# A change to a kernel

A Trainium2 kernel in raw Bass. Each change is traced through the code before it is run; then its result is given, and at the end why.

## The inputs

From the reference program:

~~~python
D_MODEL = 1024
BATCH = 1
SEQ = 256
DEPTH = 2
NORM_EPS = 1e-6
ROPE_THETA = 500000.0
A_HEADS = 4
A_HEAD_DIM = 64
A_WIDTH = A_HEADS * A_HEAD_DIM
A_DECAY_LORA = 64
A_ICLR_LORA = 64
A_GATE_LORA = 160
A_GN_EPS = 64e-5
A_SIZES = (A_WIDTH, A_WIDTH, A_WIDTH, A_DECAY_LORA, A_ICLR_LORA, A_GATE_LORA)
A_PROJ = sum(A_SIZES)
B_HEADS = 4
B_HEAD_DIM = 64
B_WIDTH = B_HEADS * B_HEAD_DIM
B_ROT_DIM = B_HEAD_DIM // 4
B_PATTERNS = ((128, 1), (512, 4), (2048, 16))
B_BLOCK = 128
B_PROJ = 3 * B_WIDTH
C_HEADS = 4
C_NOPE_DIM = 128
C_ROPE_DIM = 64
C_V_DIM = 128
C_Q_LORA = 256
C_KV_LORA = 128
C_WIDTH = C_HEADS * C_V_DIM
C_Q_BLOCK = 128
C_PROJ = C_Q_LORA + C_KV_LORA + C_ROPE_DIM
MIX_WIDTH = A_WIDTH + B_WIDTH + C_WIDTH
P_TOTAL = A_PROJ + B_PROJ + C_PROJ
D_FF = ((8 * D_MODEL + 767) // 768) * 256
HEAD_DIM = 64
MEM_HEADS = 4
MEM_WIDTH = MEM_HEADS * HEAD_DIM
SB_HEADS = (D_MODEL - MEM_WIDTH) // (2 * HEAD_DIM)
MOBA_HEADS = SB_HEADS
SB_WIDTH = SB_HEADS * HEAD_DIM
def setup_inputs(seed=0):
    out = dict(first_inputs(seed))
    for name, value in second_inputs(seed + 1).items():
        if name != "x":
            out[name + "_2"] = value
    return out
def setup_inputs(seed=0):
    import zlib
    import numpy as np
    out = dict(_drawn_inputs(seed))
    spreads = {}
    factors = {'attn_norm_g': 2.669,
     'a_decay_up': 5.286,
     'a_k_k': 7.391,
     'a_k_a': 5.259,
     'a_ln_w': 6.452,
     'a_ln_b': 5.55,
     'c_q_norm_g': 8.0,
     'c_kv_norm_g': 8.0,
     'final_norm_g': 2.668,
     'norm_g_2': 5.115,
     'mem_norm_g_2': 8.0,
     'final_norm_g_2': 2.797}
    for name, (base, spread) in spreads.items():
        noise = np.random.default_rng([zlib.crc32(name.encode()), seed]).standard_normal(out[name].shape)
        drawn = base * np.exp(spread * noise) if base else spread * noise
        out[name] = __import__('jax').numpy.asarray(drawn.astype(out[name].dtype))
    for name, factor in factors.items():
        out[name] = (out[name] * factor).astype(out[name].dtype)
    return out
~~~

## The kernel

This version passes the check below. Parts that the changes do not touch are left out, as marked.

~~~python
import math
from contextlib import ExitStack
import numpy as np
import concourse.bass as bass
from concourse import mybir
fp32 = mybir.dt.float32
f32r = mybir.dt.float32r
i32 = mybir.dt.int32
ALU = mybir.AluOpType
ACT = mybir.ActivationFunctionType
AX = mybir.AxisListType
T, D, DEPTH, P = 256, 1024, 2, 128
NT = T // P
KT = D // P
# ... lines 15 to 28 left out
MIXED = [T_WA, T_XG, T_MISC] + list(range(T_K, T_V + 2))
# ... lines 30 to 32 left out
S_SBQ, S_SBK, S_MBQ, S_MBK, S_MEQ, S_GATE = 0, 3, 6, 9, 12, 14
# ... lines 34 to 46 left out
_columns("both", [("ident", 128), ("blk", 128), ("ones", 128), ("rotb", 128), ("causal", 256), ("zero", 1), ("one", 1),
# ... lines 48 to 50 left out
_columns("second", [("sbneg", 384), ("sbbias", 384), ("trisb", 128), ("cos2", 256), ("sin2", 256)])
def constants():
# ... lines 53 to 95 left out
    put("sbbias", np.where(past, 0.0, NEG))
    put("trisb", row >= col)
    inv = np.float32(THETA) ** (-np.arange(8, dtype=np.float32) * np.float32(2.0) / np.float32(16))
    ch = p % HD
# ... lines 100 to 107 left out
class Chain:
    def __init__(self, eng, sem, own):
        self.eng, self.sem, self.own, self.count = eng, sem, own, {}
    def post(self, ins, name=None):
        name = name or self.own
        self.count[name] = self.count.get(name, 0) + 1
        ins.then_inc(self.sem(name), 1)
# ... lines 115 to 117 left out
    def __call__(self, ins, name=None):
        self.post(ins, name)
        self.sync(name)
class Stream:
# ... lines 122 to 126 left out
    def load(self, sp, i, src):
# ... lines 128 to 130 left out
        sp.dma_start(self.raw[i % self.RAW], src).then_inc(self.chunk_in[i % self.RAW], 16)
# ... lines 132 to 141 left out
    def hi_part(self, raw, split):
        return self.nc.scalar.activation(split[0], raw, ACT.Copy)
# ... lines 144 to 150 left out
class PieceStream(Stream):
# ... lines 152 to 157 left out
    def split_hi(self, act, i, p):
# ... lines 159 to 164 left out
        self.nc.scalar.activation(hi, self.piece(self.raw[i % self.RAW], p), ACT.Copy).then_inc(self.hi_ready, 1)
# ... lines 166 to 173 left out
class Ahead:
    def __init__(self, K, st, n, raw, split):
        self.K, self.st, self.n, self.raw, self.split = K, st, n, raw, split
    def load(self, sp, src):
        st = self.st
        for x in range(2):
# ... lines 180 to 183 left out
            sp.dma_start(self.raw[x], src[x]).then_inc(self.K.sem("ahead_in"), 16)
# ... lines 185 to 199 left out
class Kernel:
# ... lines 201 to 215 left out
        self.cst_sb = {"both": self.sb("consts_both", [P, WIDTH["both"]])}
        self.banks = [ctx.enter_context(nc.psum_tensor(f"bank{i}", [P, 512], fp32)) for i in range(8)]
    def sb(self, name, shape, dt=fp32, c=None):
        return (c or self.ctx).enter_context(self.nc.sbuf_tensor(name, shape, dt))
    def sem(self, name):
        if name not in self.sems:
            self.sems[name] = self.ctx.enter_context(self.nc.semaphore(name))
        return self.sems[name]
    def cst(self, name):
        array, at, w = CONSTS[name]
        return self.cst_sb[array][:, at:at + w]
    def clear(self):
        with self.nc.Block() as block:
            @block.sync
            def _(sp):
                numbers = [s.num for s in self.sems.values()]
                sp.sem_clear(range(min(numbers), max(numbers) + 1))
    def norm_transpose(self, pe, tag, src, b=0):
        for k in range(KT):
            for t in range(NT):
                at = (k % 2) * T + t * P
                last = self.nc.tensor.transpose(self.banks[b + k // 2][:, at:at + P],
                                                src[:, t, k * P:(k + 1) * P], self.cst("ident"))
            if k % 2:
                last.then_inc(self.sem(tag + "transposed"), 1)
    def norm_hi(self, act, tag, g, HI, b=0):
        for k in range(KT):
            if k % 2 == 0:
                act.wait_ge(self.sem(tag + "transposed"), k // 2 + 1)
            self.nc.scalar.activation(HI[:, k, :], self.banks[b + k // 2][:, (k % 2) * T:(k % 2 + 1) * T],
                                      ACT.Identity, bias=self.cst("zero"),
                                      scale=g[:, k:k + 1]).then_inc(self.sem(tag + "h_hi"), 1)
# ... lines 248 to 254 left out
    def rms(self, act, tag, src, scratch, n=0):
        for t in range(NT):
            self.nc.scalar.activation(scratch, src[:, t, :], ACT.Square, bias=self.cst("zero"),
                                      accum_out=self.SS[:, n + t:n + t + 1]).then_inc(self.sem(tag + "squares"), 1)
            act.wait_ge(self.sem(tag + "squares"), t + 1)
        self.nc.scalar.activation(self.RS[:, n:n + NT], self.SS[:, n:n + NT], ACT.Sqrt, scale=1.0 / D,
                                  bias=self.cst("eps")).then_inc(self.sem(tag + "rms"), 1)
    def rms_inverse(self, dve, tag, n=0):
        dve.wait_ge(self.sem(tag + "rms"), 1)
        RS = self.RS[:, n:n + NT]
# ... lines 265 to 278 left out
    def mm_channel(self, pe, st, i, bank, HI, LO, tag=None):
# ... lines 280 to 312 left out
class Attention:
    def __init__(self, K, c, tag, groups, bank):
        self.K, self.groups = K, groups
        self.banks = K.banks[bank:bank + 4]
# ... lines 317 to 330 left out
    def softmax_max(self, dve, ch, g, kt, scale, bias, ts=range(NT)):
        V, nh = self.K.nc.vector, self.groups[g]
        for t in ts:
            n, i = kt[t], nh // 2
            by = scale if isinstance(scale, float) else scale[:, t:t + 1]
            dve.wait_ge(self.K.sem("scores"), NT * g + t + 1)
            for b in range(2):
                src = self.banks[(2 if t == 0 else 0) + b][:, 0:i * n].rearrange("p (i n) -> p i n", i=i)
                dst = self.PRS[g][:, t, b:nh:2, 0:n]
                if bias is None:
                    ch.post(V.tensor_scalar(dst, src, by, None, ALU.mult))
                else:
                    row = bias[t].rearrange("p (i n) -> p i n", i=1).to_broadcast([P, i, n])
                    ch.post(V.scalar_tensor_tensor(dst, src, by, row, ALU.mult, ALU.add))
# ... lines 345 to 347 left out
    def softmax_exp(self, act, g, kt, ts=range(NT)):
        for t in ts:
            act.wait_ge(self.K.sem("maxes"), NT * g + t + 1)
            for x in range(self.groups[g]):
                pr = self.PRS[g][:, t, x, 0:kt[t]]
                last = self.K.nc.scalar.activation(pr, pr, ACT.Exp, bias=self.NM[:, t, x:x + 1],
                                                   accum_out=self.SU[:, t, x:x + 1])
            last.then_inc(self.K.sem("exps"), 1)
    def softmax_div(self, dve, ch, g, kt, ts=range(NT)):
        V, nh = self.K.nc.vector, self.groups[g]
# ... lines 358 to 377 left out
    def copy_T(self, act, g, kt):
        w = kt[0] + kt[1]
        for x in range(self.groups[g]):
            act.wait_ge(self.K.sem("probs_T"), self.before(g) + x + 1)
            self.K.nc.scalar.activation(self.PRT[:, x, 0:w], self.banks[x][:, 0:w],
                                        ACT.Copy).then_inc(self.K.sem("probs_T_sb"), 1)
# ... lines 384 to 392 left out
def block_setup(K):
    nc, io, sem, RT = K.nc, K.io, K.sem, K.RT
    V = nc.vector
    with ExitStack() as c:
# ... lines 397 to 399 left out
        with nc.Block() as block:
            @block.sync
            def _(sp):
                sp.dma_start(POSI[:, :], io["positions"]).then_inc(sem("pos_in"), 16)
                sp.dma_start(K.cst_sb["both"][:, :], io["consts_both"]).then_inc(sem("consts_in"), 16)
                sp.dma_start(K.X[:, :, :], io["x"].rearrange("b (t p) d -> p (b t) d", p=P)).then_inc(sem("x_in"), 16)
                sp.dma_start(K.PRM[:, :], io["prm"][0]).then_inc(sem("prm_in"), 16)
                ahead.load(sp, [io["w_mix1"][0, i] for i in range(2)])
                sp.wait_ge(sem("x_in"), 16)
                sp.wait_ge(sem("prm_in"), 16)
            @block.vector
            def _(dve):
                ch = Chain(dve, sem, "dve_step")
                dve.wait_ge(sem("pos_in"), 16)
                dve.wait_ge(sem("consts_in"), 16)
                ch(V.tensor_copy(pos[:, :], POSI[:, :]))
                c1 = 6.28125
                c2 = float(np.float32(int((2 * math.pi - c1) * 2 ** 21) / 2 ** 21))
                c3 = 2 * math.pi - c1 - c2
                magic = 1.5 * 2.0 ** 23
                pi = float(np.nextafter(np.float32(math.pi), np.float32(0)))
                for f in range(2):
                    ch(V.tensor_scalar(ang[:, :], pos[:, :], K.cst("freq")[:, f:f + 1], None, ALU.mult))
                    ch(V.tensor_scalar(turns[:, :], ang[:, :], 1.0 / (2 * math.pi), None, ALU.mult))
                    ch(V.tensor_scalar(turns[:, :], turns[:, :], magic, None, ALU.add))
                    ch(V.tensor_scalar(turns[:, :], turns[:, :], -magic, None, ALU.add))
                    for part in (c1, c2, c3):
                        ch(V.scalar_tensor_tensor(ang[:, :], turns[:, :], -part, ang[:, :], ALU.mult, ALU.add))
                    ch(V.tensor_scalar(RT[:, 2 * f + 1, :], ang[:, :], pi, -pi, ALU.min, ALU.max))
                    ch(V.tensor_scalar(r[:, :], ang[:, :], math.pi / 2, None, ALU.add))
                    ch(V.tensor_scalar(turns[:, :], r[:, :], pi, -2 * math.pi, ALU.is_gt, ALU.mult))
                    ch(V.tensor_tensor(r[:, :], r[:, :], turns[:, :], ALU.add))
                    ch(V.tensor_scalar(RT[:, 2 * f, :], r[:, :], pi, -pi, ALU.min, ALU.max), "angles")
                ahead.split_lo(dve)
            @block.scalar
            def _(act):
                ahead.split_hi(act)
                act.wait_ge(sem("angles"), 2)
                act.wait_ge(sem("consts_in"), 16)
                nc.scalar.activation(RT[:, :, :], RT[:, :, :], ACT.Sin, bias=K.cst("zero")).then_inc(sem("tables"), 1)
                act.wait_ge(sem("tables"), 1)
        K.clear()
def block_mix1(K, layer):
    nc, io, sem, cst, banks = K.nc, K.io, K.sem, K.cst, K.banks
    V, S, TE, G = nc.vector, nc.scalar, nc.tensor, nc.gpsimd
    HI, LO, RT = K.HI, K.LO, K.RT
    with ExitStack() as c:
# ... lines 447 to 450 left out
        PRM = K.PRM
# ... lines 452 to 455 left out
        PJ = K.sb("proj", [P, N_PT, T], c=c)
# ... lines 457 to 460 left out
        HALF = K.sb("half_prm", [P, 4], c=c)
# ... lines 462 to 472 left out
        KD, BD, BON = two(flat(11)), two(flat(12)), two(flat(3))
# ... lines 474 to 505 left out
        def rope(src, rot, f, dst, ch, name):
            ch.post(V.tensor_tensor(R1[:, :, :], src, RT[:, 2 * f:2 * f + 1, :].to_broadcast([P, 2, T]), ALU.mult))
            ch(V.tensor_tensor(R2[:, :, :], two(rot), RT[:, 2 * f + 1:2 * f + 2, :].to_broadcast([P, 2, T]), ALU.mult))
            ch(V.tensor_tensor(dst, R1[:, :, :], R2[:, :, :], ALU.add), name)
        def rope_one(src, rot, f, dst, ch, name):
            ch.post(V.tensor_tensor(R1[:, 0, :], src, RT[:, 2 * f, :], ALU.mult))
            ch(V.tensor_tensor(R2[:, 0, :], rot, RT[:, 2 * f + 1, :], ALU.mult))
            ch(V.tensor_tensor(dst, R1[:, 0, :], R2[:, 0, :], ALU.add), name)
# ... lines 514 to 517 left out
        def mix_shift(act, q):
# ... lines 519 to 523 left out
            for x, t in enumerate(mixed_tiles(q)):
                S.activation(SHF[:, x, 1:T + 1], PJ[:, t, :], ACT.Identity, bias=cst("zero"),
                             scale=prm(Q_MU, MIXED.index(t))).then_inc(sem("shifted"), 1)
        def mix_add(dve, q):
            dve.wait_ge(sem("shifted"), mixed_up_to(q))
            for x, t in enumerate(mixed_tiles(q)):
                m = MIXED.index(t)
                V.scalar_tensor_tensor(PJ[:, t, :], PJ[:, t, :], MU1[:, m:m + 1], SHF[:, x, 0:T], ALU.mult,
                                       ALU.add).then_inc(sem("mixed"), 1)
# ... lines 533 to 562 left out
        def tokens_pe(pe, n):
# ... lines 564 to 569 left out
            src, bank = ((KD, 7), (BD, 5))[n]
            for t in range(NT):
                for i in range(2):
                    last = TE.transpose(by_unit(banks[bank], t, i),
                                        src[:, i, t * P:(t + 1) * P], cst("ident"))
            last.then_inc(sem("tokens_T"), 1)
        def grams_pe(pe, t):
# ... lines 577 to 583 left out
            for i in range(2):
                for kb, src in enumerate((KD, BD)):
                    for hb in range(2):
                        for jj in range(2):
                            at_, tok = (2 * i + kb) * P, slice(i * T + (2 * t + jj) * CL, i * T + (2 * t + jj + 1) * CL)
                            last = TE.matmul(banks[2 * t + hb][part(jj), at_:at_ + P],
                                             src[part(hb), i, (2 * t + jj) * CL:(2 * t + jj + 1) * CL],
# ... lines 591 to 825 left out
        def shift(act, q):
# ... lines 827 to 831 left out
            for x, t in enumerate(mixed_tiles(q)):
                S.activation(SHF[:, x, 1:T + 1], PJ[:, t, :], ACT.Identity, bias=cst("zero"),
                             scale=prm(Q_MU, MIXED.index(t))).then_inc(sem("shifted"), 1)
        def lora_tanh(act):
            act.wait_ge(sem("mixed"), 2)
            S.activation(TH[0:64, 0, :], PJ[0:64, T_WA, :], ACT.Tanh,
                         bias=cst("zero")[0:64, :]).then_inc(sem("lora_in"), 1)
            S.activation(SX[:, 0, :], PJ[:, T_XG, :], ACT.Tanh, scale=0.5,
                         bias=cst("zero")).then_inc(sem("xg_tanh"), 1)
            act.wait_ge(sem("mixed"), 3)
            S.activation(SX[:, 1, :], PJ[:, T_MISC, :], ACT.Tanh, scale=0.5,
                         bias=cst("zero")).then_inc(sem("xg_tanh"), 1)
        def lora_out(act):
            act.wait_ge(sem("lora_out"), 1)
            for n, dst in enumerate((two(TZ), TA)):
                for i in range(2):
                    S.activation(dst[:, i, :], banks[n][:, i * T:(i + 1) * T], ACT.Tanh, scale=0.5,
                                 bias=HALF[:, 2 * n + i:2 * n + i + 1]).then_inc(sem("tanhs"), 1)
        def kk_squares(act):
            act.wait_ge(sem("mixed"), 5)
            for i in range(2):
                S.activation(KKS[:, i, :], PJ[:, T_K + i, :], ACT.Square, scale=prm(Q_KK, i),
                             bias=cst("zero")).then_inc(sem("kk_sq"), 1)
        def kk_raw(act):
            act.wait_ge(sem("tanhs"), 4)
            for i in range(2):
                S.activation(T1[:, i, :], TA[:, i, :], ACT.Identity, scale=KA2[:, 0, i:i + 1],
                             bias=KA2[:, 1, i:i + 1]).then_inc(sem("k_factor"), 1)
            for i in range(2):
                S.activation(KK[:, i, :], PJ[:, T_K + i, :], ACT.Identity, scale=prm(Q_KK, i),
                             bias=cst("zero")).then_inc(sem("kk_raw"), 1)
        def gate_out(act):
            act.wait_ge(sem("gate_sum"), 1)
            S.activation(GG[:, :, :], two(banks[2][:, :]), ACT.Copy).then_inc(sem("gate_out"), 1)
        def decay_keys(act):
            act.wait_ge(sem("decay_sum"), 1)
            S.activation(EN[:, :, :], two(ER), ACT.Exp, scale=-HALF_DECAY, bias=cst("zero")).then_inc(sem("decays"), 1)
        def decay_queries(act):
            act.wait_ge(sem("decays"), 1)
            act.wait_ge(sem("decay_sum"), 2)
            S.activation(ER, ER, ACT.Exp, scale=HALF_DECAY, bias=cst("zero")).then_inc(sem("decays"), 1)
            S.activation(EA, EA, ACT.Exp, scale=HALF_DECAY, bias=cst("zero")).then_inc(sem("decays"), 1)
        def decay_between(act):
            act.wait_ge(sem("fx_sum"), 1)
            S.activation(FX[:, :, :], FX[:, :, :], ACT.Exp, scale=HALF_DECAY, bias=cst("zero")).then_inc(sem("fx"), 1)
        def kk_root(act):
            act.wait_ge(sem("kk_ss"), 1)
            act.wait_ge(sem("decay_sum"), 2)
            S.activation(T2[:, :, :], two(banks[3][:, :]), ACT.Sqrt, bias=cst("zero")).then_inc(sem("kk_norm"), 1)
        def gate_scale(act):
            act.wait_ge(sem("gated_bonus"), 2)
            for i in range(2):
                S.activation(GG[:, i, :], GG[:, i, :], ACT.Identity, bias=cst("zero"),
                             scale=prm(Q_LW, i)).then_inc(sem("gate_scaled"), 1)
        def tokens_sb(act, n):
            dst, bank = ((VT, 4), (KTT, 7), (BTT, 5), (RHS[:, :, 0, :], 4), (RHS[:, :, 1, :], 5))[n]
            act.wait_ge(sem("tokens_T"), n + 1)
            S.activation(dst, chunks(banks[bank][:, :]), ACT.Copy).then_inc(sem("tokens"), 1)
        def lat_squares_key(act):
            act.wait_ge(sem("projected"), 2)
            S.activation(SQ[:, 0, :], PJ[:, T_CKV, :], ACT.Square, bias=cst("zero")).then_inc(sem("lat_sq"), 1)
        def lat_squares_query(act):
            act.wait_ge(sem("projected"), 6)
            S.activation(SQ[:, 1:3, :], PJ[:, T_CQ:T_CQ + 2, :], ACT.Square, bias=cst("zero")).then_inc(sem("lat_sq"), 1)
            for k in range(2):
                S.activation(CN[:, 1 + k, :], PJ[:, T_CQ + k, :], ACT.Identity, bias=cst("zero"),
                             scale=prm(Q_CQ, k)).then_inc(sem("cq_scaled"), 1)
        def lat_root(act):
            act.wait_ge(sem("lat_ss"), 1)
            S.activation(R1[:, 0, :], banks[5][:, 0:T], ACT.Sqrt, scale=1.0 / 128,
                         bias=cst("eps")).then_inc(sem("lat_rms"), 1)
            S.activation(RSQ[:, :], banks[5][:, T:T + NT], ACT.Sqrt, scale=1.0 / 256,
                         bias=cst("eps")).then_inc(sem("lat_rms"), 1)
# ... lines 905 to 908 left out
        def dil_values_sb(act):
            act.wait_ge(st.chunk_used, C_IN1)
            for t in range(NT):
                S.activation(DV[:, t, :], banks[4][:, t * T:(t + 1) * T], ACT.Copy,
                             scale=K.RS[:, t:t + 1]).then_inc(sem("v_projected"), 1)
        def solved(act, t):
            act.wait_ge(sem("solve"), t + 1)
            S.activation(WU[:, 4 * t:4 * t + 4, :, :], banks[t][:, :].rearrange("p (u e c) -> p u e c", u=4, e=2),
                         ACT.Copy, scale=-1.0).then_inc(sem("solved"), 1)
        def lat_sb(act, n):
            act.wait_ge(sem("lat_out"), n + 1)
            if n == 3:
                S.activation(CKR, banks[5][:, 0:T], ACT.Copy).then_inc(sem("lat_sb"), 1)
            elif n < 6:
                dst, bank = {0: (CQN[:, 0:2, :], 6), 1: (CQN[:, 2:4, :], 7), 2: (CQR, 4),
                             4: (CKN[:, 0:2, :], 6), 5: (CKN[:, 2:4, :], 7)}[n]
                S.activation(dst, two(banks[bank][:, :]), ACT.Copy).then_inc(sem("lat_sb"), 1)
            else:
                S.activation(CV[:, n - 6, :], banks[n][:, :], ACT.Copy).then_inc(sem("lat_sb"), 1)
        def y_squares(act):
            act.wait_ge(sem("y_sum"), 1)
            for hb in range(2):
                S.activation(YQ[:, hb * T:(hb + 1) * T], banks[2 + hb][:, 0:T], ACT.Square,
                             bias=cst("zero")).then_inc(sem("y_sq"), 1)
        def y_root(act):
            act.wait_ge(sem("y_ss"), 1)
            S.activation(VAR[:, :], VAR[:, :], ACT.Sqrt, scale=1.0 / HD, bias=cst("gn_eps")).then_inc(sem("y_std"), 1)
        def ya_hi(act):
            act.wait_ge(sem("ya_out"), 1)
            S.activation(HI[:, 0:2, :], YC[:, :, :], ACT.Copy).then_inc(sem("ya_hi"), 1)
        def yb_hi(act):
            act.wait_ge(sem("values"), 1)
            S.activation(HI[:, 2:4, :], two(banks[4][:, :]), ACT.Copy).then_inc(sem("yb_hi"), 1)
        def yc_hi(act):
            act.wait_ge(sem("values"), 2)
            for i in range(2):
                S.activation(HI[:, 4 + 2 * i:6 + 2 * i, :], two(banks[4 + i][:, :]), ACT.Copy).then_inc(sem("yc_hi"), 1)
# ... lines 946 to 949 left out
        def mix(dve, q):
            dve.wait_ge(sem("shifted"), mixed_up_to(q))
            for x, t in enumerate(mixed_tiles(q)):
                m = MIXED.index(t)
                V.scalar_tensor_tensor(PJ[:, t, :], PJ[:, t, :], MU1[:, m:m + 1], SHF[:, x, 0:T], ALU.mult,
                                       ALU.add).then_inc(sem("mixed"), 1)
        MID = CL // 2 - 1
        cum = CUM.rearrange("p (i j c) -> p i j c", i=2, j=NJ)
        def decay_scan(dve, ch):
            dve.wait_ge(sem("tanhs"), 2)
            ch(V.tensor_scalar(TZ, TZ, 1.0, None, ALU.add))
            ch(V.tensor_tensor_scan(CUM, cst("within"), TZ, 0.0, ALU.mult, ALU.add))
# ... lines 962 to 966 left out
        def decay_steps(dve, ch):
            ch(V.tensor_tensor(FX[:, :, :], cum[:, :, 0:3, CL - 1], cum[:, :, 0:3, MID], ALU.subtract))
            ch(V.tensor_tensor(FX[:, :, :], FX[:, :, :], cum[:, :, 1:4, MID], ALU.add), "fx_sum")
# ... lines 970 to 984 left out
        def removal(dve, ch):
            dve.wait_ge(sem("tanhs"), 4)
            ch.post(V.scalar_tensor_tensor(B1[:, :, :], TA[:, :, :], 1.0, KK[:, :, :], ALU.add, ALU.mult))
# ... lines 988 to 997 left out
        def bonus_gate(dve):
            dve.wait_ge(sem("gate_out"), 1)
            for i in range(2):
                V.scalar_tensor_tensor(BON[:, i, :], BON[:, i, :], prm(Q_LB, i), GG[:, i, :], ALU.add,
# ... lines 1002 to 1010 left out
        def inv_start_y(dve, ch, t):
            dve.wait_ge(sem("grams_sb"), 2 * t + 2)
            ch.post(V.tensor_tensor(XY[:, t, 1, :, :], GM[:, 4 * t:4 * t + 4, 2, :], each(cst("nlev0"), 4), ALU.mult))
        def inv_start_x(dve, ch, t):
            dve.wait_ge(sem("gram_t"), 1)
            for hb in range(2):
                ch.post(V.tensor_tensor(XY[:, t, 0, 2 * hb:2 * hb + 2, :], chunks(banks[hb][:, t * P:(t + 1) * P]),
                                        each(cst("nlev0t"), 2), ALU.mult))
        def inv_start(dve, ch):
            ch.sync()
            for t in range(NT):
                xy = XY[:, t, :, :, :].rearrange("p e u c -> p (e u) c")
                ch.post(V.tensor_tensor(xy, xy, each(cst("ident64"), 8), ALU.add), "inv_xy")
# ... lines 1024 to 1030 left out
        def lat_norm(dve, ch):
            dve.wait_ge(sem("lat_rms"), 2)
            ch.post(V.reciprocal(RSQ[:, :], RSQ[:, :]))
# ... lines 1034 to 1036 left out
            ch.post(V.tensor_scalar(RSQ[:, :], RSQ[:, :], LAT_SCALE, None, ALU.mult))
# ... lines 1038 to 1043 left out
        def carried(dve, ch):
            dve.wait_ge(sem("query"), 1)
            for j in (1, 2):
                ch.post(V.tensor_tensor(MTS[:, j - 1, :, :], chunks(banks[3 - j % 2][:, 0:P]), each(cst("ident64"), 2),
                                        ALU.add), "carried")
        def query_sb(dve, ch):
            odd = lambda ap: ap.rearrange("p i (j c) -> p i j c", c=CL)[:, :, 1:4:2, :]
            ch.post(V.tensor_tensor(RP[:, :, 1:4:2, :], banks[2][:, P:P + T].rearrange("p (i j c) -> p i j c", i=2, j=2),
                                    odd(RD), ALU.add), "query_sb")
            ch.post(V.tensor_tensor(RP[:, :, 2, :], chunks(banks[3][:, P:2 * P]), RD[:, :, 2 * CL:3 * CL], ALU.add),
# ... lines 1054 to 1070 left out
        def y_variance(dve):
            dve.wait_ge(sem("y_sq"), 2)
            V.tensor_reduce(VAR[:, :], chunks(YQ), AX.X, ALU.add).then_inc(sem("y_ss"), 1)
        def y_scale(dve, ch):
            dve.wait_ge(sem("y_std"), 1)
            ch(V.reciprocal(VAR[:, :], VAR[:, :]))
            for hb in range(2):
                ch.post(V.tensor_tensor(YA.rearrange("p (x b c) -> p b x c", b=2, c=CL)[:, hb, :, :],
# ... lines 1079 to 1081 left out
        def ya_out(dve, ch):
# ... lines 1083 to 1085 left out
            ch(V.tensor_tensor(YC[:, :, :], YC[:, :, :], BON[:, :, :], ALU.add), "ya_out")
# ... lines 1087 to 1098 left out
        with nc.Block() as block:
            @block.sync
            def _(sp):
                st.load(sp, 2, row_of(io["w_mix1"], layer, 2, slice(None), slice(None)))
                sp.dma_start(SML[:, :], row_of(io["small"], layer, slice(None), slice(None))).then_inc(sem("small_in"), 16)
                st.load(sp, 3, row_of(io["w_mix1"], layer, 3, slice(None), slice(None)))
                sp.dma_start(K.cst_sb["first"][:, :], io["consts_first"]).then_inc(sem("consts_in"), 16)
                for i in range(4, N):
                    st.load(sp, i, row_of(io["w_mix1"], layer, i, slice(None), slice(None)))
                ahead.load(sp, [row_of(io["w_ffn"], layer, i, slice(None), slice(None)) for i in range(2)])
            @block.tensor
            def _(pe):
# ... lines 1111 to 1206 left out
            @block.scalar
            def _(act):
# ... lines 1209 to 1280 left out
            @block.vector
            def _(dve):
                ch = Chain(dve, sem, "dve_step")
                K.norm_lo(dve, "", PRM[:, Q_G:Q_G + KT], HI, LO)
                ch.post(V.tensor_scalar(MU1[:, :], PRM[:, Q_MU:Q_MU + 9], -1.0, 1.0, ALU.mult, ALU.add), "params")
                ch.post(V.tensor_scalar(HALF[:, :], PRM[:, Q_W0:Q_W0 + 4], 0.5, None, ALU.mult), "params")
                ch.post(V.tensor_scalar(KA2[:, 0, :], PRM[:, Q_KA:Q_KA + 2], 0.5, None, ALU.mult), "params")
                ch.post(V.tensor_scalar(KA2[:, 1, :], PRM[:, Q_KA:Q_KA + 2], -0.5, 1.0, ALU.mult, ALU.add), "params")
                ch.post(V.memset(SHF[:, :, 0:1], 0.0), "params")
# ... lines 1290 to 1305 left out
                dve.wait_ge(sem("consts_in"), 16)
# ... lines 1307 to 1391 left out
                for n in range(2):
# ... lines 1393 to 1396 left out
                    for t in range(NT):
# ... lines 1398 to 1400 left out
                        ch(V.tensor_tensor(xs, xs, banks[2 * n + t][:, :], ALU.add))
            @block.gpsimd
            def _(pool):
                pool.wait_ge(sem("xg_tanh"), 2)
                G.tensor_scalar(SX[:, :, :], SX[:, :, :], 0.5, 0.5, ALU.mult, ALU.add).then_inc(sem("xg_sig"), 1)
                pool.wait_ge(sem("k2"), 1)
                pool.wait_ge(sem("decays"), 3)
                G.tensor_tensor(KD[:, :, :], K2[:, :, :], EN[:, :, :], ALU.mult).then_inc(sem("kr_ready"), 1)
                pool.wait_ge(sem("mixed"), 7)
                for i in range(2):
                    G.tensor_tensor(RD[:, i, :], PJ[:, T_R + i, :], ER[:, i * T:(i + 1) * T],
                                    ALU.mult).then_inc(sem("kr_ready"), 1)
        K.clear()
def block_ffn(K, layer):
    nc, io, sem, cst, banks = K.nc, K.io, K.sem, K.cst, K.banks
    V, S, TE = nc.vector, nc.scalar, nc.tensor
    HI, LO = K.HI, K.LO
    with ExitStack() as c:
# ... lines 1419 to 1430 left out
        for w in FBLOCKS:
            for _ in range(2):
# ... lines 1433 to 1458 left out
        with nc.Block() as block:
            @block.sync
            def _(sp):
                load(sp)
            @block.tensor
            def _(pe):
                K.norm_transpose(pe, "", K.X, 2)
                for s, (a, m, w) in enumerate(units):
                    b, up = s // 2, s % 2
                    if s >= 3:
                        pe.wait_ge(sem("up_used" if (s - 3) % 2 else "gate_used"), NT * ((s - 3) // 2 + 1))
                    outs = [[bk[:, 0:w]] for bk in pair(s)]
                    for q in range(m):
                        st.arrived(pe, a + q)
                        K.mm_token(pe, st, a + q, outs, range(q * KT // m, (q + 1) * KT // m), HI, LO, q == 0, q == m - 1,
                                   None if s else "")
                    if not up and b:
                        transposes(pe, b - 1)
                pe.wait_ge(sem("gate_used"), NT * NB)
                pe.wait_ge(sem("up_used"), NT * (NB - 1))
                for q in range(FK // 2):
                    i = first_down + q
                    st.arrived(pe, i)
                    if q == 1:
                        transposes(pe, NB - 1)
                    pe.wait_ge(sem("gated_lo"), q + 1)
                    K.mm_token(pe, st, i, [[banks[2 * t + n][:, :] for n in range(2)] for t in range(NT)],
                               (2 * q, 2 * q + 1), GHI, GLO, q == 0, q == FK // 2 - 1,
                               done="out_done" if i == N - 1 else None)
            def hi_T(act, b):
                for q in range(FBLOCKS[b] // T):
                    n = 2 * b + q
                    act.wait_ge(sem("gated_T"), n + 1)
                    S.activation(GHI[:, 4 * b + 2 * q:4 * b + 2 * q + 2, :], two(banks[6 + q][:, :]),
                                 ACT.Copy).then_inc(sem("gated_hi"), 1)
# ... lines 1494 to 1499 left out
            @block.scalar
            def _(act):
                K.norm_hi(act, "", GF, HI, 2)
                for i in range(1, 3):
                    st.split_hi(act, i)
                K.rms(act, "", K.X, SQUARES[:, :])
                for s, (a, m, w) in enumerate(units):
                    b, up = s // 2, s % 2
                    for q in range(m):
                        if q == m - 1:
                            act.wait_ge(st.chunk_used, a + m)
                            if not up:
                                for t in range(NT):
                                    if b:
                                        act.wait_ge(sem("up_used"), NT * (b - 1) + t + 1)
                                    act.wait_ge(sem("rs"), 1)
                                    S.activation(SIL[:, t, 0:w], pair(s)[t][:, 0:w], ACT.Silu,
                                                 bias=cst("zero"), scale=K.RS[:, t:t + 1]).then_inc(sem("gate_used"), 1)
                        if a + q + 3 < N:
                            st.split_hi(act, a + q + 3)
                    if not up and b:
                        hi_T(act, b - 1)
                hi_T(act, NB - 1)
                for i in range(first_down + 3, N):
                    st.split_hi(act, i)
                ahead.split_hi(act)
            @block.vector
            def _(dve):
                ch = Chain(dve, sem, "dve_step")
                K.norm_lo(dve, "", GF, HI, LO, 2)
                for i in range(1, 3):
                    st.split_lo(dve, i)
                K.rms_inverse(dve, "")
                for s, (a, m, w) in enumerate(units):
                    b, up = s // 2, s % 2
                    for q in range(m):
                        if q == m - 1:
                            if up:
                                dve.wait_ge(sem("gate_used"), NT * (b + 1))
                                dve.wait_ge(st.chunk_used, a + m)
                                for t in range(NT):
                                    if b:
                                        dve.wait_ge(sem("gated_T"), 2 * b)
                                    ch.post(V.scalar_tensor_tensor(GU[:, t, 0:w], pair(s)[t][:, 0:w], K.RS[:, t:t + 1],
                                                                   SIL[:, t, 0:w], ALU.mult, ALU.mult), "up_used")
                        if a + q + 3 < N:
                            st.split_lo(dve, a + q + 3)
                    if not up and b:
                        lo_T(dve, b - 1)
                lo_T(dve, NB - 1)
                for i in range(first_down + 3, N):
                    st.split_lo(dve, i)
                ahead.split_lo(dve)
                for t in range(NT):
                    for n in range(2):
                        dve.wait_ge(sem("out_done"), 2 * t + n + 1)
                        xs = K.X[:, t, n * 512:(n + 1) * 512]
                        ch(V.tensor_tensor(xs, xs, banks[2 * t + n][:, :], ALU.add))
        K.clear()
def block_final(K, gain, out=None):
    nc, sem, X = K.nc, K.sem, K.X
    with ExitStack() as c:
        GB = K.sb("final_g_" + gain, [P, D], c=c)
        XS = K.sb("final_squares_" + gain, [P, D], c=c)
        with nc.Block() as block:
            @block.sync
            def _(sp):
                sp.dma_start(GB[:, :], K.io[gain]).then_inc(sem("gain_in"), 16)
                if out is not None:
                    for t in range(NT):
                        sp.wait_ge(sem("final"), t + 1)
                        sp.dma_start(out[0, t * P:(t + 1) * P, :], X[:, t, :]).then_inc(sem("stored"), 16)
                    sp.wait_ge(sem("stored"), 16 * NT)
            @block.scalar
            def _(act):
                K.rms(act, "", X, XS[:, :])
            @block.vector
            def _(dve):
                K.rms_inverse(dve, "")
                dve.wait_ge(sem("gain_in"), 16)
                for t in range(NT):
                    nc.vector.scalar_tensor_tensor(X[:, t, :], X[:, t, :], K.RS[:, t:t + 1], GB[:, :], ALU.mult,
                                                   ALU.mult).then_inc(sem("final"), 1)
        K.clear()
def block_mix2(K, layer):
    nc, io, sem, cst, banks = K.nc, K.io, K.sem, K.cst, K.banks
    V, S, TE, G = nc.vector, nc.scalar, nc.tensor, nc.gpsimd
# ... lines 1587 to 1589 left out
    with ExitStack() as c:
# ... lines 1591 to 1593 left out
        PRM = K.PRM
# ... lines 1595 to 1603 left out
        PJ = K.sb("proj2", [P, N_PT2, T], c=c)
# ... lines 1605 to 1610 left out
        ZS = K.sb("sb_z", [P, 6, 384], c=c)
        LL = K.sb("sb_l", [P, 6, 384], c=c)
# ... lines 1613 to 1615 left out
        BC = lambda name, n: cst(name).rearrange("p (h c) -> p h c", h=1).to_broadcast([P, n, 384])
# ... lines 1617 to 1662 left out
                last = TE.matmul(o, MLO[:, k, tok], hi[:, w], start=False, stop=(k == KT - 1))
                if q == C_OUT - 1 and p == 3:
                    last.then_inc(sem("out_done"), 1)
            if q < C_OUT - 1 and p == 3:
                last.then_inc(st.chunk_used, 1)
        def mem_spread(pe):
            pe.wait_ge(sem("roped"), 1)
            pe.wait_ge(sem("mem_rs_diag"), NT)
            TE.matmul(banks[0][:, 0:T], cst("ones"), DG[:, 1, :], start=True,
                      stop=True).then_inc(sem("mem_rs_spread"), 1)
        def stick_scores(pe, h):
# ... lines 1674 to 1680 stand in the diff
            TE.matmul(o[:, T:384], k[:, P:T], q[:, P:T], start=True, stop=True).then_inc(sem("sb_s"), 1)
# ... lines 1682 to 1688 stand in the diff
            TE.matmul(o[:, 0:T], cst("trisb"), LM[:, h, 0:T], start=True, stop=False)
            TE.matmul(o[:, P:T], cst("ones"), LM[:, h, T:384], start=False, stop=True)
            TE.matmul(o[:, T:384], cst("trisb"), LM[:, h, T:384], start=True, stop=True).then_inc(sem("sb_sum"), 1)
        def stick_values(pe, i):
            if i == 0:
                pe.wait_ge(sem("sb_arg"), 6)
                projected(pe, Q_V + 1)
            pe.wait_ge(sem("sb_w"), 2 * i + 2)
            for h in (2 * i, 2 * i + 1):
                o = banks[4 + i // 2][rows(h), (i % 2) * T:(i % 2 + 1) * T]
                TE.matmul(o, value2(h * HD, HD, 0), LL[:, h, 0:T], start=True, stop=False)
# ... lines 1700 to 1712 stand in the diff
            act.wait_ge(sem("sb_exp"), x + 1)
            w = slice(3 * x, 3 * x + 3)
            S.activation(LL[:, w, :], LL[:, w, :], ACT.Ln, bias=cst("one")).then_inc(sem("sb_l"), 1)
        def stick_weights(act, h):
            act.wait_ge(sem("sb_arg"), h + 1)
# ... lines 1718 to 1728 stand in the diff
        MASK = [cst("causal")[:, P:T], cst("causal")]
        GROUPS = ((0, CAUSAL, MASK), (4, CAUSAL, MASK), (0, FULL, None))
        OUT_BANK = (0, 4, 0)
        def soft_scores(pe, g, t):
            base, kt, _ = GROUPS[g]
            if g == 0 and t == 0:
                pe.wait_ge(sem("roped"), 3)
            if g == 0 and t == 1:
                pe.wait_ge(sem("mem_rs_row"), 1)
            if g == 1 and t == 0:
                pe.wait_ge(sem("probs_T_sb"), 4)
# ... lines 1740 to 1757 left out
        def soft_values(pe, g):
            base, kt, _ = GROUPS[g]
# ... lines 1760 to 1786 left out
        def rope(dve, ch, i):
            tab = lambda n: cst(n).rearrange("p (j t) -> p j t", j=1).to_broadcast([P, 2, T])
            dve.wait_ge(sem("turned"), i + 1)
            src = PJ[:, S_MBQ + 2 * i:S_MBQ + 2 * i + 2, :]
            ch.post(V.tensor_tensor(R1[:, :, :], src, tab("cos2"), ALU.mult))
            ch(V.tensor_tensor(R2[:, :, :], two(banks[i][:, :]), tab("sin2"), ALU.mult))
            ch(V.tensor_tensor(src, R1[:, :, :], R2[:, :, :], ALU.add), "roped")
        def gate(act, p):
# ... lines 1795 to 1797 left out
            S.activation(GT[:, 2 * p:2 * p + 2, :], PJ[:, S_GATE + 2 * p:S_GATE + 2 * p + 2, :], ACT.Silu,
                         bias=cst("zero")).then_inc(sem("gates"), 1)
# ... lines 1800 to 1804 left out
        def gated_hi(act, p):
            act.wait_ge(sem("gated"), p + 1)
            S.activation(MHI[:, 2 * p:2 * p + 2, :], OUT[:, 2 * p:2 * p + 2, :], ACT.Copy).then_inc(sem("gated_hi"), 1)
# ... lines 1808 to 1812 left out
        def out_copy(act, bank, tile, n):
            src = bank[:, 0:n * T].rearrange("p (j t) -> p j t", j=n)
            S.activation(OUT[:, tile:tile + n, :], src, ACT.Copy).then_inc(sem("out_sb"), 1)
# ... lines 1816 to 1822 left out
        def values_sb(act, q):
            act.wait_ge(st.chunk_used, q + 1)
            for t in range(NT):
                n = t if q < Q_MV else NT + t
                dst = PV[:, q - Q_V, t, :] if q < Q_MV else MV[:, t, :]
                S.activation(dst, banks[6 + q % 2][:, t * T:(t + 1) * T], ACT.Copy,
                             scale=K.RS[:, n:n + 1]).then_inc(sem("v_projected"), 1)
        def mem_squares(act, t):
            act.wait_ge(sem("mem_tokens_in"), 16)
            act.wait_ge(sem("mem_squares") if t else sem("squares"), t or NT)
            S.activation(SQUARES[:, :], MEMT[:, t, :], ACT.Square, bias=cst("zero"),
                         accum_out=K.SS[:, NT + t:NT + t + 1]).then_inc(sem("mem_squares"), 1)
        def mem_root(act):
            act.wait_ge(sem("mem_squares"), NT)
            S.activation(K.RS[:, NT:2 * NT], K.SS[:, NT:2 * NT], ACT.Sqrt, scale=1.0 / D,
                         bias=cst("eps")).then_inc(sem("mem_rms"), 1)
        def mem_hi(act, ks):
            act.wait_ge(sem("mem_in"), 16)
            for k in ks:
                S.activation(MHI[:, k, :], MEM[:, k, :], ACT.Identity, bias=cst("zero"),
                             scale=PRM[:, KT + k:KT + k + 1]).then_inc(sem("mem_h_hi"), 1)
# ... lines 1844 to 1861 left out
        with nc.Block() as block:
            @block.sync
            def _(sp):
                st.load(sp, 2, row_of(io["w_mix2"], layer, 2, slice(None), slice(None)))
                st.load(sp, 3, row_of(io["w_mix2"], layer, 3, slice(None), slice(None)))
                st.load(sp, 4, row_of(io["w_mix2"], layer, 4, slice(None), slice(None)))
                sp.dma_start(K.cst_sb["second"][:, :], io["consts_second"]).then_inc(sem("consts_in"), 16)
                st.load(sp, 5, row_of(io["w_mix2"], layer, 5, slice(None), slice(None)))
                sp.dma_start(MEM[:, :, :], io["mem_channels"]).then_inc(sem("mem_in"), 16)
                st.load(sp, 6, row_of(io["w_mix2"], layer, 6, slice(None), slice(None)))
                sp.dma_start(MEMT, io["mem"]).then_inc(sem("mem_tokens_in"), 16)
                for i in range(7, N):
                    st.load(sp, i, row_of(io["w_mix2"], layer, i, slice(None), slice(None)))
                sp.wait_ge(sem("mem_h_lo"), KT)
                sp.dma_start(PRM[:, :], row_of(io["prm_after_mix2"], layer, slice(None), slice(None))).then_inc(sem("prm_in"), 16)
                ahead.load(sp, [row_of(io["w_after_mix2"], layer, i, slice(None), slice(None)) for i in range(2)])
                sp.wait_ge(sem("prm_in"), 16)
            @block.tensor
            def _(pe):
# ... lines 1881 to 1895 left out
                pe.wait_ge(sem("consts_in"), 16)
# ... lines 1897 to 1942 left out
                    for p in range(4):
                        out_part(pe, q, p)
            @block.scalar
            def _(act):
                K.norm_hi(act, "", PRM[:, 0:KT], HI)
                st.split_hi(act, 1, 0)
                K.rms(act, "", K.X, SQUARES[:, :])
                st.split_hi(act, 1, 1)
                st.split_hi(act, 2, 0)
                st.split_hi(act, 2, 1)
                st.split_hi(act, 3, 0)
# ... lines 1954 to 1978 stand in the diff
                st.split_hi(act, 9, 1)
                values_sb(act, 7)
                mem_squares(act, 0)
                mem_squares(act, 1)
                mem_root(act)
                st.split_hi(act, 10, 0)
                st.split_hi(act, 10, 1)
                values_sb(act, 8)
                st.split_hi(act, 11, 0)
                st.split_hi(act, 11, 1)
                soft_exp(act, 0, 0)
# ... lines 1990 to 2033 left out
            @block.vector
            def _(dve):
                ch = Chain(dve, sem, "dve_step")
                K.norm_lo(dve, "", PRM[:, 0:KT], HI, LO)
                st.split_lo(dve, 1, 0)
                K.rms_inverse(dve, "")
                K.rms_diagonal(dve, "", DG[:, 0, :])
                st.split_lo(dve, 1, 1)
                K.rms_row(dve, "", banks[0], K.RSB[:, :])
                st.split_lo(dve, 2, 0)
                evacuate(dve, 0)
                st.split_lo(dve, 2, 1)
                evacuate(dve, 1)
                st.split_lo(dve, 3, 0)
                st.split_lo(dve, 3, 1)
                evacuate(dve, 2)
# ... lines 2050 to 2071 stand in the diff
                st.split_lo(dve, 9, 1)
                mem_diagonal(dve)
                st.split_lo(dve, 10, 0)
                st.split_lo(dve, 10, 1)
                mem_row(dve)
                evacuate(dve, 9)
                soft_max(dve, ch, 0, 0)
                st.split_lo(dve, 11, 0)
                st.split_lo(dve, 11, 1)
                soft_max(dve, ch, 0, 1)
                evacuate(dve, 10)
                stick_args(dve, ch, 0)
# ... lines 2084 to 2121 left out
                gated_lo(dve, 3)
                st.split_lo(dve, 18, 0)
                st.split_lo(dve, 18, 1)
                st.split_lo(dve, 19, 0)
                st.split_lo(dve, 19, 1)
                for n in range(2):
                    if n == 0:
                        dve.wait_ge(st.chunk_used, N - 1)
                    else:
                        ahead.split_lo(dve)
                    for t in range(NT):
                        if n:
# ... lines 2134 to 2146 stand in the diff
        K = Kernel(nc, ctx, io)
        block_setup(K)
        with nc.Fori(0, DEPTH) as layer:
            block_mix1(K, layer)
            block_ffn(K, layer)
        block_final(K, "gain1")
        with nc.Fori(0, DEPTH) as layer:
            block_mix2(K, layer)
        block_final(K, "gain2", out)
def tiles_k(w, cols):
    layers, k, _ = w.shape
    return w[:, :, cols].reshape(layers, k // P, P, len(cols)).transpose(0, 2, 1, 3)
# ... lines 2159 to 2245 left out
~~~

## The check

Each version is built for the chip and then run in the instruction-level simulator with its race detector on. The run must end, and the outputs must be finite and agree with the reference within bounds. A version can fail by a data race, a semaphore race, a deadlock, NaN or inf, wrong values, a read of memory that it has not written, or a refusal by the build. The simulator fills memory that was never written with NaN and refuses most reads of bytes that still belong to an earlier tile.

## Change 1, to the kernel above

~~~diff
--- before.py
+++ after.py
@@ -1674,7 +1674,8 @@
             if h == 0:
                 projected(pe, 2)
             if h >= 2:
-                pe.wait_ge(sem("sb_z"), 2 * (h - 1))
+                pe.wait_ge(sem("sb_abs"), h - 1)
+                pe.wait_ge(sem("sb_zm"), h - 1)
             q, k = PJ[rows(h), S_SBQ + h // 2, :], PJ[rows(h), S_SBK + h // 2, :]
             o = banks[4 + h % 2]
             TE.matmul(o[:, 0:T], k[:, 0:P], q, start=True, stop=True)
@@ -1682,7 +1683,8 @@
         def stick_sums(pe, h):
             pe.wait_ge(sem("sb_lom"), 1 + h // 3)
             if h < 2:
-                pe.wait_ge(sem("sb_z"), 12)
+                pe.wait_ge(sem("sb_abs"), 6)
+                pe.wait_ge(sem("sb_zm"), 6)
             else:
                 pe.wait_ge(sem("sb_arg"), h - 1)
             o = banks[4 + h % 2]
@@ -1700,13 +1702,16 @@
                 last = TE.matmul(o[:, P:T], value2(h * HD, HD, 1), LL[:, h, T:384], start=False, stop=True)
             last.then_inc(sem("sb_out"), 1)
         SB_SCALE = HD ** -0.5
-        def stick_z(act, h):
+        def stick_abs(act, h):
             act.wait_ge(sem("sb_s"), h + 1)
-            src = banks[4 + h % 2][:, 0:384]
-            S.activation(ZS[:, h, :], src, ACT.Copy, scale=SB_SCALE).then_inc(sem("sb_z"), 1)
-            S.activation(LL[:, h, :], src, ACT.Abs, scale=SB_SCALE, bias=cst("zero")).then_inc(sem("sb_z"), 1)
+            S.activation(LL[:, h, :], banks[4 + h % 2][:, 0:384], ACT.Abs, scale=SB_SCALE,
+                         bias=cst("zero")).then_inc(sem("sb_abs"), 1)
+        def stick_masked(dve, ch, h):
+            dve.wait_ge(sem("sb_s"), h + 1)
+            ch.post(V.scalar_tensor_tensor(ZS[:, h, :], banks[4 + h % 2][:, 0:384], SB_SCALE, cst("sbbias"),
+                                           ALU.mult, ALU.add), "sb_zm")
         def stick_exp(act, x):
-            act.wait_ge(sem("sb_z"), 6 * x + 6)
+            act.wait_ge(sem("sb_abs"), 3 * x + 3)
             w = slice(3 * x, 3 * x + 3)
             S.activation(LL[:, w, :], LL[:, w, :], ACT.Exp, scale=-1.0, bias=cst("zero")).then_inc(sem("sb_exp"), 1)
         def stick_log(act, x):
@@ -1718,11 +1723,11 @@
             S.activation(LL[:, h, :], LL[:, h, :], ACT.Exp, bias=cst("zero")).then_inc(sem("sb_w"), 1)
         def stick_softplus(dve, ch, x):
             dve.wait_ge(sem("sb_l"), x + 1)
+            dve.wait_ge(sem("sb_zm"), 3 * x + 3)
             w = slice(3 * x, 3 * x + 3)
             ch(V.scalar_tensor_tensor(LL[:, w, :], ZS[:, w, :], 0.0, LL[:, w, :], ALU.max, ALU.add), "sb_sp")
             ch(V.tensor_tensor(LM[:, w, :], LL[:, w, :], BC("sbneg", 3), ALU.mult), "sb_lom")
         def stick_args(dve, ch, h):
-            dve.wait_ge(sem("sb_zm"), 1 + h // 3)
             dve.wait_ge(sem("sb_sum"), h + 1)
             ch.post(V.tensor_tensor(LL[:, h, :], banks[4 + h % 2][:, 0:384], ZS[:, h, :], ALU.add), "sb_arg")
         CAUSAL, FULL = [P, T], [T, T]
@@ -1954,25 +1959,25 @@
                 st.split_hi(act, 3, 1)
                 st.split_hi(act, 4, 0)
                 st.split_hi(act, 4, 1)
-                stick_z(act, 0)
-                stick_z(act, 1)
+                stick_abs(act, 0)
+                stick_abs(act, 1)
                 st.split_hi(act, 5, 0)
                 st.split_hi(act, 5, 1)
                 mem_hi(act, range(0, 4))
-                stick_z(act, 2)
+                stick_abs(act, 2)
                 st.split_hi(act, 6, 0)
                 st.split_hi(act, 6, 1)
-                stick_z(act, 3)
+                stick_abs(act, 3)
                 mem_hi(act, range(4, 8))
                 stick_exp(act, 0)
                 stick_log(act, 0)
                 st.split_hi(act, 7, 0)
                 st.split_hi(act, 7, 1)
-                stick_z(act, 4)
+                stick_abs(act, 4)
                 values_sb(act, 6)
                 st.split_hi(act, 8, 0)
                 st.split_hi(act, 8, 1)
-                stick_z(act, 5)
+                stick_abs(act, 5)
                 stick_exp(act, 1)
                 st.split_hi(act, 9, 0)
                 stick_log(act, 1)
@@ -2050,22 +2055,29 @@
                 st.split_lo(dve, 4, 0)
                 evacuate(dve, 3)
                 st.split_lo(dve, 4, 1)
+                dve.wait_ge(sem("consts_in"), 16)
+                stick_masked(dve, ch, 0)
+                stick_masked(dve, ch, 1)
                 st.split_lo(dve, 5, 0)
                 evacuate(dve, 4)
                 st.split_lo(dve, 5, 1)
+                stick_masked(dve, ch, 2)
                 mem_lo(dve, range(0, 4))
                 st.split_lo(dve, 6, 0)
                 evacuate(dve, 5)
                 st.split_lo(dve, 6, 1)
+                stick_masked(dve, ch, 3)
                 mem_lo(dve, range(4, 8))
                 dve.wait_ge(sem("consts_in"), 16)
                 stick_softplus(dve, ch, 0)
                 st.split_lo(dve, 7, 0)
                 st.split_lo(dve, 7, 1)
                 rope(dve, ch, 0)
+                stick_masked(dve, ch, 4)
                 st.split_lo(dve, 8, 0)
                 st.split_lo(dve, 8, 1)
                 rope(dve, ch, 1)
+                stick_masked(dve, ch, 5)
                 rope(dve, ch, 2)
                 st.split_lo(dve, 9, 0)
                 stick_softplus(dve, ch, 1)
@@ -2134,13 +2146,6 @@
                             dve.wait_ge(sem("out_done"), t + 1)
                         xs = K.X[:, t, n * 512:(n + 1) * 512]
                         ch(V.tensor_tensor(xs, xs, banks[4 + 2 * n + t][:, :], ALU.add))
-            @block.gpsimd
-            def _(pool):
-                pool.wait_ge(sem("consts_in"), 16)
-                for x in range(2):
-                    pool.wait_ge(sem("sb_sp"), x + 1)
-                    G.tensor_tensor(ZS[:, 3 * x:3 * x + 3, :], ZS[:, 3 * x:3 * x + 3, :], BC("sbbias", 3),
-                                    ALU.add).then_inc(sem("sb_zm"), 1)
         K.clear()
 def program(nc, io, out):
     with ExitStack() as ctx:
~~~

### Trace

1. Hunks in diff order.
- `stick_scores`: for `h >= 2` the wait `sb_z >= 2*(h-1)` becomes `sb_abs >= h-1` and `sb_zm >= h-1`; it guards banks 4 and 5.
- `stick_sums`: for `h < 2`, `sb_z >= 12` becomes `sb_abs >= 6` and `sb_zm >= 6`; same banks.
- `stick_z` splits: `stick_abs` on ScalarE writes `LL[:, h, :]`; the new `stick_masked` on VectorE writes `ZS[:, h, :]` from the same bank, with `sbbias` added.
- `stick_exp`: `sb_z >= 6x+6` becomes `sb_abs >= 3x+3`.
- `stick_softplus` gains `sb_zm >= 3x+3`; `stick_args` loses its `sb_zm` wait.
- ScalarE body: renames in place.
- VectorE body: six `stick_masked` calls and an early `consts_in` wait.
- The gpsimd body, which added `sbbias` to `ZS`, is removed.

2. Counts.
`sb_s` rises once per head; both readers wait `h + 1`.
At h=2 PE waits 1 and 1: head 0's two reads of bank 4 are complete. At h=3 it waits 2 and 2, covering head 1 in bank 5. At h=5 it waits 4 and 4, covering head 3 in bank 5.
One engine posts each semaphore, so `sb_abs` reaching n means the first n `stick_abs` completed, and likewise for `sb_zm`.
`stick_sums(0)` and `(1)` wait 6 and 6, so heads 4 and 5 have left banks 4 and 5. For h=2 the wait is `sb_arg >= 1`, head 0's last read of bank 4. Every rewrite is ordered after both readers.

3. `stick_exp(0)` waits `sb_abs >= 3`, and x=1 waits 6. The old factor 6 counted two posts per head; the new 3 counts one. `LL` slots 0 to 2 and 3 to 5 are written first. This agrees.

4. Can `stick_softplus` or `stick_args` read `ZS` too early?
`stick_softplus(0)` waits `sb_zm >= 3` and reads heads 0 to 2; x=1 waits 6.
`stick_args(dve, ch, 0)` is printed after `evacuate(dve, 10)`, well after `stick_softplus(dve, ch, 1)` on the same queue, so the wait for 6 has already passed for every head. By the Trainium skill's VectorE page, a semaphore makes VectorE's own read-after-write safe where its automatic DRAIN does not, and this wait supplies it. The dropped wait is therefore covered.
No old writer of `ZS` remains: the gpsimd block was the only in-place one, and the `sb_sp` wait that ordered it went with it. `sb_sp` is still posted and synced by `ch(...)`.

5. Values.
Formerly the max saw `z*scale` and the bias came afterwards. Now it sees `z*scale + sbbias`.
Where `past` holds the bias is 0.0, so the value is the same. Elsewhere the bias is `NEG`, so if `NEG` is large and negative the max gives 0 instead of `max(z, 0)`. The result reaches `LM` only through the multiplication by `sbneg`.
The `sbneg` and `NEG` definitions are left out. The old form put unmasked finite softplus into those positions and still had to drop them from the sums, so `sbneg` must already zero them.
`LL` there is overwritten by `stick_args` as bank plus `ZS`, the same sum as before. `Abs` still reads the raw score, so the logarithm is unchanged.

6. Is the new instruction legal?
`V.scalar_tensor_tensor(ZS[:, h, :], banks[...][:, 0:384], SB_SCALE, cst("sbbias"), ...)` has one PSUM input, one SBUF input of `[P, 384]` (declared 384 wide) and an immediate. The PSUM page allows a VectorE instruction one PSUM tensor input. The output is `[P, 384]` in SBUF. `SB_SCALE` is defined before the function.

7. Who fills `sbbias` first?
It lies in `consts_second`, loaded under `consts_in`. The new `dve.wait_ge(sem("consts_in"), 16)` stands directly before `stick_masked(dve, ch, 0)`. The load is issued after `st.load(sp, 4, ...)`, whose chunk `split_lo(dve, 4, 1)` has already consumed, so sync does not stall ahead of it. Closed by that wait line.

8. Do the VectorE insertions close a cycle?
`stick_masked(0)` and `(1)` need `sb_s` 1 and 2. Scores 0 needs `projected(pe, 2)`, and `evacuate(dve, 2)` is earlier on VectorE.
Scores 2 needs `sb_zm >= 1`, posted before `split_lo(5, 0)`.
`stick_masked(2)` stands before `split_lo(6, 0)` and `evacuate(5)`. ScalarE holds `stick_abs(2)` before `split_hi(6, 0)`, as `stick_z(2)` did, so PE must already issue scores 2 before chunk 6; chunk 5's pieces are split before it.
Scores 3 likewise precedes chunk 7, scores 4 chunk 8, scores 5 chunk 9. In each case VectorE has posted `sb_zm` for head h-2.
`stick_masked(4)` follows `rope(0)` and `stick_masked(5)` follows `rope(1)`; these wait for `turned` 1 and 2 from PE. Scores 4 needs only `sb_zm` 3 and scores 5 only 4, both before `rope(0)`.
The remaining danger is `stick_sums(0)`, which needs `sb_zm` 6, if PE issues it before turn 1. PE lines 1897 to 1942 are left out. `rope(1)` precedes `split_lo(9, 0)`, so turns 0 and 1 come before chunk 9, whereas the sums' consumer `stick_args(0)` comes after `evacuate(10)`. No cycle is shown.

9. Do both engines read one bank together?
`stick_abs(h)` and `stick_masked(h)` both wait only for `sb_s >= h+1`, and both read `banks[4 + h % 2][:, 0:384]` on all partitions. Nothing orders them. The PSUM page says two engines on one bank and quadrant raise `PSUM_COLLISION` on silicon, reads against reads included. On the chip this is a real hazard.
The check, however, is a simulator with a race detector, and both accesses are reads: no order between them changes a value.
The passing code bears on this. `norm_hi` posts `h_hi` once per `k` while two successive `k` share bank `b + k // 2`. If `norm_lo`, left out, follows per `k`, VectorE reads that bank while ScalarE reads its other half. That suggests read against read is tolerated but does not prove it.

10. Leftovers. No printed line still waits on `sb_z`. `G` becomes unused, which is harmless. `K.clear()` covers all semaphore numbers, `sb_abs` and `sb_zm` included.

11. Weighing. Counts, values, operands and constants close. Two doubts remain: the unordered double read of banks 4 and 5, and the unseen place of `stick_sums(0)`. The riskiest new access is `stick_masked`'s read of the bank: its write side is closed by `pe.wait_ge(sem("sb_zm"), h - 1)` and the `>= 6` pair, and the overlap with `stick_abs` is read against read. The forecast is a pass, with a bank conflict as the likeliest failure.

Verdict before the run: it passes the check (chance of passing: 77 in 100).

### Result

The version failed with a data race.

~~~text
PsumBankConflict: PSUM bank conflict (core 0): Activation READ(bank4) and the earlier DVE READ(bank4) both use PSUM bank 4, partitions 0-31, and nothing orders them: the earlier instruction is DVE instruction #550 and engine Activation is only synchronized with DVE instructions through #546.
Prior Instruction I-5304 : DVE TensorScalarPtr wait:S[sb_s]>=1 out=[dt.float32@sb_z_set:[[2304, 128], [1, 384]]] in=[dt.float32@bank4_set:[[512, 128], [1, 384]], 0.125, dt.float32@consts_second_set+384:[[1408, 128], [1, 384]]] op0=AluOpType.mult reverse0=False op1=AluOpType.add reverse1=False apply_transpose=False is_tensor_scalar_addr=False is_scalar_tensor_tensor=True is_tensor_tensor_scan=False negate_second_output=False  update:S[sb_zm]++1
Current Instruction I-5060 : ACT Activation wait:S[sb_s]>=1 out=[dt.float32@sb_l_set:[[2304, 128], [1, 384]]] in=[dt.float32@bank4_set:[[512, 128], [1, 384]], dt.float32@consts_both_set+768:[[774, 128], [1, 1]], 0.125, 0] func=ActivationFunctionType.Abs  update:S[sb_abs]++1
~~~

## Trying a fix

Step 9 found this: DVE #550, `stick_masked(0)`, and the Activation `Abs` read bank4 with only `sb_s>=1` each; Activation knows DVE through #546. One order per head is needed. A `sb_abs` wait in the shared helper supplies all six and keeps ScalarE's earlier pacing.

~~~diff
--- before.py
+++ after.py
@@ -1709,4 +1709,5 @@
         def stick_masked(dve, ch, h):
             dve.wait_ge(sem("sb_s"), h + 1)
+            dve.wait_ge(sem("sb_abs"), h + 1)
             ch.post(V.scalar_tensor_tensor(ZS[:, h, :], banks[4 + h % 2][:, 0:384], SB_SCALE, cst("sbbias"),
                                            ALU.mult, ALU.add), "sb_zm")
~~~

`sb_abs` reaches h + 1 only when head h's `Abs` has completed, so the two reads of banks 4 and 5 can no longer overlap, while PE still waits for both. The new VectorE waits follow the matching `split_lo` calls, and ScalarE needs no later `sb_zm` before them, so no printed cycle forms. The left-out place of `stick_sums(0)` against the rope turns remains the main deadlock risk; a pass is likely. Chance of passing: 87 in 100.

The patched version passed the check.

The run confirms that one `sb_abs` wait in `stick_masked` clears the bank conflict for all six heads, and that the version ends, so the left-out place of `stick_sums(0)` closes no cycle; it was not run on a chip. The patch cures the fault by a real order. It gives up the overlap of the two reads of one head. The kept `sb_s` wait is implied by the new one.

## Why change 1 failed

The deciding rule stands in the Trainium skill's PSUM page: two different engines may not access one bank and quadrant at the same time, reads against reads included. Before the change, `stick_z` issued both reads on ScalarE, so no second engine was there. On a chip, overlapping reads raise `PSUM_COLLISION` and mostly return wrong data, as that page measured for ScalarE-read with VectorE-read. This kernel on a chip: not run.

The trace in hindsight. Step 9 went wrong in its conclusion. It found the pair, noted "Nothing orders them" and cited the rule, then closed with "both accesses are reads: no order between them changes a value". That treats the check as a test of values only, but its detector also covers PSUM bank conflicts. Step 11 carried the same error into the forecast, by setting the overlap aside as read against read.

The support from `norm_hi` was no evidence: it rested on an assumed wait inside `norm_lo`, whose body is not printed. The printed lines sufficed: two engines, one bank expression, the same `sb_s` wait, and nothing between the readers.

Steps 2 to 4 hold: the counts put PE's rewrites after both readers, and the readers of `ZS` after its writer. They never ordered the two readers of the bank against each other.

Step 8's doubt about `stick_sums(0)` is not a fault in the patched version, which keeps those waits, adds a stricter one to `stick_masked` and ends.

To carry over. When a change moves a read or write of PSUM to another engine, look for a wait, or a chain of waits, that orders it against each access that a different engine makes to the same bank and quadrant. A shared wait on the producer is not enough, because two reads that may overlap there are a conflict too.
